# A change to a kernel

A Trainium2 kernel in Tile. Each change is traced through the code before it is run; then its result is given, and at the end why.

## The inputs

From the reference program:

~~~python
D_MODEL = 1024
BATCH = 1
SEQ = 512
DEPTH = 1
F32 = jnp.float32
EPS = 1e-6
MEM_LEN = 256
GRID_W = 64
CONV_W = 3
ML_HEADS = 4
ML_HEAD_DIM = 128
ML_WIDTH = ML_HEADS * ML_HEAD_DIM
ML_CHUNK = 64
NA_HEADS = 8
NA_HEAD_DIM = 64
NA_WIDTH = NA_HEADS * NA_HEAD_DIM
NA_WIN_ROWS_MAX = 8
NA_WIN_COLS = 16
XA_HEADS = 4
XA_HEAD_DIM = 128
XA_WIDTH = XA_HEADS * XA_HEAD_DIM
N_BRANCHES = 3
D_FF = 2816
IN_SPLITS = (ML_WIDTH, ML_WIDTH, ML_WIDTH, ML_WIDTH, 4 * ML_HEADS, 3 * NA_WIDTH, XA_WIDTH, N_BRANCHES * D_MODEL)
IN_WIDTH = sum(IN_SPLITS)
NEG_INIT = -1e30
kernel_name = "hybrid_mlstm_natten_memxattn_block"
_drawn_inputs = setup_inputs
def setup_inputs(seed: int = 0) -> dict:
    key = jax.random.key(seed)
    ks = jax.random.split(key, 24)
    def dense(k, shape, fan_in):
        return jax.random.normal(k, shape, F32) * (fan_in ** -0.5)
    def gain(k, shape):
        return 1.0 + 0.05 * jax.random.normal(k, shape, F32)
    def small(k, shape, scale):
        return scale * jax.random.normal(k, shape, F32)
    L = DEPTH
    return {
        "x": jax.random.normal(ks[0], (BATCH, SEQ, D_MODEL), F32),
        "mem": jax.random.normal(ks[1], (BATCH, MEM_LEN, D_MODEL), F32),
        "mix_norm_g": gain(ks[2], (L, D_MODEL)),
        "w_in": dense(ks[3], (L, D_MODEL, IN_WIDTH), D_MODEL),
        "b_ml_igate": small(ks[4], (L, 2, ML_HEADS), 0.1),
        "b_ml_fgate": jnp.linspace(3.0, 6.0, ML_HEADS, dtype=F32) + small(ks[5], (L, 2, ML_HEADS), 0.1),
        "w_ml_conv": dense(ks[6], (L, CONV_W, 2 * ML_WIDTH), CONV_W),
        "b_ml_conv": small(ks[7], (L, 2 * ML_WIDTH), 0.02),
        "ml_norm_g": gain(ks[8], (L, ML_WIDTH)),
        "na_rpb": small(ks[9], (L, NA_HEADS, 2 * NA_WIN_ROWS_MAX - 1, 2 * NA_WIN_COLS - 1), 0.1),
        "mem_norm_g": gain(ks[10], (L, D_MODEL)),
        "w_mem_kv": dense(ks[11], (L, D_MODEL, 2 * XA_WIDTH), D_MODEL),
        "b_merge_gate": small(ks[12], (L, N_BRANCHES * D_MODEL), 0.02),
        "w_br_ml": dense(ks[13], (L, ML_WIDTH, D_MODEL), ML_WIDTH),
        "w_br_na": dense(ks[14], (L, NA_WIDTH, D_MODEL), NA_WIDTH),
        "w_br_xa": dense(ks[15], (L, XA_WIDTH, D_MODEL), XA_WIDTH),
        "w_out": dense(ks[16], (L, D_MODEL, D_MODEL), D_MODEL),
        "ffn_norm_g": gain(ks[17], (L, D_MODEL)),
        "w_ffn_up": dense(ks[18], (L, D_MODEL, 2 * D_FF), D_MODEL),
        "w_ffn_conv": dense(ks[19], (L, CONV_W, D_FF), CONV_W),
        "b_ffn_conv": small(ks[20], (L, D_FF), 0.02),
        "w_ffn_down": dense(ks[21], (L, D_FF, D_MODEL), D_FF),
        "final_norm_g": gain(ks[22], (D_MODEL,)),
    }
def setup_inputs(seed=0):
    import zlib
    import numpy as np
    out = dict(_drawn_inputs(seed))
    spreads = {}
    factors = {'b_ml_igate': 36.913,
     'b_ml_conv': 8.0,
     'ml_norm_g': 14.486,
     'na_rpb': 26.037,
     'mem_norm_g': 8.0,
     'b_merge_gate': 8.0,
     'b_ffn_conv': 16.286,
     'ffn_norm_g': 4.592}
    for name, (base, spread) in spreads.items():
        noise = np.random.default_rng([zlib.crc32(name.encode()), seed]).standard_normal(out[name].shape)
        drawn = base * np.exp(spread * noise) if base else spread * noise
        out[name] = __import__('jax').numpy.asarray(drawn.astype(out[name].dtype))
    for name, factor in factors.items():
        out[name] = (out[name] * factor).astype(out[name].dtype)
    return out
~~~

## The kernel

This version passes the check below. Parts that the changes do not touch are left out, as marked.

~~~python
import math
from contextlib import ExitStack
import numpy as np
import concourse.bass as bass
import concourse.tile as tile
from concourse import mybir
from concourse.masks import make_identity
from concourse._compat import with_exitstack
F32 = mybir.dt.float32
F32R = mybir.dt.float32r
AF = mybir.ActivationFunctionType
ALU = mybir.AluOpType
AX = mybir.AxisListType
P = 128
S = 512
D = 1024
KT = D // P
NT = S // P
M = 256
DFF = 2816
FT = DFF // P
HF = FT // 2
HB = (HF + 1) // 2
Hf = S // 2
NU = 15
WARM = 14
RM, RB = 0.7, 1.25
RATE = 1.0
EPS = 1e-6
NEG = -1e30
BW = 1088
GAP = 16
HI256 = 48
HWD, HWT = 544, 576
UNIT = 2112
ROWS, GW = 8, 64
CW = (0, 8, 24, 32)
C_ML = (128.0 ** -0.5) / 4.0
XSC = 128.0 ** -0.5
GK = math.sqrt(2.0 / math.pi) * 0.044715
GC = 1.0 / 0.044715
TMC, TMK = (272, 512, 256), (4, 2, 4)
CUTS = ((0, 128, 256, 512, 1024), (0, 1024))
VEC = {}
# ... lines 45 to 49 left out
NVEC = _o
PRODUCTS = (("B11", "T3"), ("B21", "T2", "T1", "T4", "B22"))
QUARTERS = ("B11", "B12", "B21", "B22")
def block_list():
    L = []
    for i in range(4):
        L.append((("mlq", i), 1024))
    for f in range(4):
        L.append((("mlk", f), 1024))
    for c in range(3):
        for h in range(8 // TMK[c]):
            L.append((("tm", c, h), TMK[c] * TMC[c]))
    for n in ("xaq", "o", "memk", "memv", "naq", "nak"):
        for f in range(4):
            L.append(((n, f), 1024))
    for br in range(3):
        for fp in range(4):
            for f in (2 * fp, 2 * fp + 1) if br < 2 else range(8 if fp == 0 else 0):
                L.append((("g", br, f), 1024))
            L.append((("br", br, fp), 1024))
    for f in range(8):
        L.append((("out", f), 1024))
    for hh in range(2):
        for f in range(HF * hh, HF * (hh + 1)):
            L.append((("ua", f), 1024))
            L.append((("uu", f), 1024))
        for p in PRODUCTS[hh]:
            for i in range(HB):
                L.append((("dn", p, i), min(2, HF - 2 * i) * 512))
    return L
BLOCKS = block_list()
BINDEX = {}
# ... lines 82 to 88 left out
QSIZE = P * 512 * HF
QOFF = {}
for _n in QUARTERS:
    QOFF[_n] = _off
    _off += QSIZE
WTOTAL = _off
BCOLS = {n: (lambda k: P) for n in ("mlk", "o", "xaq", "memk", "naq", "nak", "g", "out", "ua", "uu")}
BCOLS.update({n: (lambda k: 512) for n in ("mlq", "memv", "dn")})
BCOLS["tm"] = lambda k: TMC[k[1]]
BCOLS["br"] = lambda k: 256
@with_exitstack
def hybrid_block(ctx, tc, xg, xT, memT, wflat, vecs, gbias, nabias, out):
    nc = tc.nc
    V, A, G, PE, SY = nc.vector, nc.scalar, nc.gpsimd, nc.tensor, nc.sync
    cp = ctx.enter_context(tc.tile_pool(name="cp", bufs=1))
    wp = ctx.enter_context(tc.tile_pool(name="wp", bufs=3))
    up = ctx.enter_context(tc.tile_pool(name="up", bufs=NU))
    sp = ctx.enter_context(tc.tile_pool(name="sp", bufs=7))
    tp = ctx.enter_context(tc.tile_pool(name="tp", bufs=2))
    mmp = ctx.enter_context(tc.tile_pool(name="mmp", bufs=4, space=bass.MemoryType.PSUM))
    atp = ctx.enter_context(tc.tile_pool(name="atp", bufs=4, space=bass.MemoryType.PSUM))
    dp = ctx.enter_context(tc.tile_pool(name="dp", bufs=1, space=bass.MemoryType.DRAM))
    uid = [0]
    def nm(s):
        uid[0] += 1
        return f"{s}_{uid[0]}"
    def unit(dt=F32):
        return up.tile([P, UNIT], dt, tag="unit", name=nm("u"))
    def scr(n=512):
        return sp.tile([P, S], F32, tag="scr", name=nm("s"))[:, :n]
    def tiny(n):
        return tp.tile([P, 32], F32, tag="tiny", name=nm("y"), bufs=12)[:, :n]
    def mmps():
        return mmp.tile([P, 512], F32, tag="mm", name=nm("mm"))
    def atps():
        return atp.tile([P, 512], F32, tag="at", name=nm("at"))
    wsum = {n: dp.tile([QSIZE], F32, name=f"wsum_{n}") for n in ("T1", "T2", "T3", "T4")}
    wide = lambda a: a.rearrange("(p n) -> p n", n=1024)
    quarter = lambda n: wsum[n] if n in wsum else wflat[QOFF[n]:QOFF[n] + QSIZE]
    def sum_steps():
        for d, n in (("T1", "B11"), ("T3", "B12")):
            A.dma_start(wide(wsum[d]), wide(quarter(n)))
            yield
        for d, n in (("T1", "B12"), ("T3", "B22")):
            G.dma_start(wide(wsum[d]), wide(quarter(n)), accum_op=ALU.add, max_dma_last_dim=8192)
            yield
        for d, n, m in (("T2", "T1", "B22"), ("T4", "T2", "B21")):
            G.dma_start(wide(wsum[d]), wide(quarter(n)))
            yield
            G.dma_start(wide(wsum[d]), wide(quarter(m)), accum_op=ALU.add, max_dma_last_dim=8192)
            yield
    sums = sum_steps()
    raws, split = {}, {}
    RAW_AHEAD, SPLIT_AHEAD = 3, 1
    st = {"raw": 0, "split": 0}
    def emit_raw(i):
        key, n = BLOCKS[i]
        _, off, _ = BINDEX[key]
        r = wp.tile([P, BW], F32, tag="raw", name=nm("wr"), bufs=3)
        raws[i] = r
        if i < 2:
            return [(r[:, a:b], wflat[off + P * a:off + P * b].rearrange("(p n) -> p n", p=P))
                    for a, b in zip(CUTS[i], CUTS[i][1:])]
        src = wflat
        if key[0] == "dn":
            src, off = (wsum[key[1]], off) if key[1] in wsum else (wflat, QOFF[key[1]] + off)
        SY.dma_start(r[:, :n], src[off:off + P * n].rearrange("(p n) -> p n", p=P))
    def halves(i):
        n, c = BLOCKS[i][1], BCOLS[BLOCKS[i][0][0]](BLOCKS[i][0])
        k = n // c
        k0 = k if n <= HWD else (k + 1) // 2
        return c, [(0, k0)] + ([(k0, k)] if k0 < k else [])
    def emit_split(i):
        key, n = BLOCKS[i]
        r = raws.pop(i)
        c, hs = halves(i)
        split[i] = []
        for a, b in hs:
            m = (b - a) * c
            h = wp.tile([P, HWT], F32R, tag="hi", name=nm("wh"), bufs=4)
            l = wp.tile([P, HWT], F32R, tag="lo", name=nm("wl"), bufs=4)
# ... lines 170 to 178 left out
            for k in range(a, b):
                q = slice((k - a) * c, (k - a + 1) * c)
                split[i].append((h[:, q], l[:, q]))
    def weights(key):
        i, _, n = BINDEX[key]
        while st["raw"] <= min(i + RAW_AHEAD, len(BLOCKS) - 1):
            emit_raw(st["raw"])
            st["raw"] += 1
        while st["split"] <= min(i + SPLIT_AHEAD, len(BLOCKS) - 1):
            emit_split(st["split"])
            st["split"] += 1
        return split.pop(i)
    def mm3(ps, lh, ll, rh, rl, start, stop):
        PE.matmul(ps, lh, rh, start=start, stop=False)
        PE.matmul(ps, lh, rl, start=False, stop=False)
        st["mm"] = PE.matmul(ps, ll, rh, start=False, stop=stop).ins
    def split_act(h, l, src, scale=1.0):
        A.activation(h, src, AF.Copy, scale=scale)
        V.scalar_tensor_tensor(l, src, scale, h.bitcast(F32), op0=ALU.mult, op1=ALU.subtract)
    vec = cp.tile([P, NVEC], F32, name="vec")
    gb = cp.tile([P, 16], F32, name="gbf")
    def vcol(name, i):
        o = VEC[name] + i
        return vec[:, o:o + 1]
    xk = []
    def load_x(k):
        if k < KT:
            t = scr()
            SY.dma_start(t, xT[k])
            xk.append(t)
    one = nc.const_aps.tensor(1.0, [P, 256], mybir.dt.bfloat16)
    pw = atps()
    for _ in range(WARM):
        PE.matmul(pw[:, :256], one[:, :P], one, start=True, stop=True)
    xgt = cp.tile([P, KT + S], F32, name="xgt")
# ... lines 214 to 231 left out
    A.activation(cp.tile([P, 2], F32, name="first"), nc.const_aps.tensor(1.0, [P, 2], F32), AF.Tanh)
    SY.dma_start(vec, vecs)
    cp.tile([P, GAP], F32, name="gap")
    ident = cp.tile([P, P], F32, name="ident")
    make_identity(nc, ident)
    ones = cp.tile([P, P], F32, name="ones")
    G.memset(ones, 1.0)
    onesr = cp.tile([P, P], F32R, name="onesr")
    G.memset(onesr.bitcast(F32), 1.0)
    nhalf = cp.tile([P, 16], F32, name="nhalf")
    G.memset(nhalf, -0.5)
    msk = []
    for d in range(2):
        sgn = 1 if d == 0 else -1
        m = cp.tile([P, P], F32, name=f"msk{d}")
        G.memset(m, 0.0)
        G.affine_select(out=m, in_=m, compare_op=ALU.is_ge, fill=NEG, base=0,
                        pattern=[[sgn, P]], channel_multiplier=-sgn)
        msk.append(m)
    pads = []
    for i in range(2):
        t = cp.tile([P, 514], F32, name=f"pad{i}")
# ... lines 254 to 256 left out
    mgbh = cp.tile([P, 24], F32, name="mgbh")
    V.tensor_scalar(mgbh, vec[:, VEC["mgb"]:VEC["mgb"] + 24], 0.5, None, op0=ALU.mult)
    ngh = cp.tile([P, 4], F32, name="ngh")
    V.tensor_scalar(ngh, vec[:, VEC["mlng"]:VEC["mlng"] + 4], 0.5, None, op0=ALU.mult)
    def two_parts(acc, ntok):
        h, l = [sp.tile([P, S], F32R, tag="scr", name=nm("s"))[:, :ntok] for _ in range(2)]
        A.activation(h, acc, AF.Copy)
        V.tensor_tensor(l, acc, h.bitcast(F32), op=ALU.subtract)
        return h, l
    def square_sums(parts, ntok):
        ps = atps()
        for i in range(2):
            st["mm"] = PE.matmul(ps[:, :ntok], onesr, parts[i], start=i == 0, stop=i == 1).ins
        return ps
    def rstd_cols(ps, ntok, tag, n=D):
        nt = ntok // P
        v, junk = tiny(nt), scr(P)
        for t in range(nt):
            V.tensor_tensor_reduce(junk, ps[:, t * P:(t + 1) * P], ident, 1.0 / n, 0.0, ALU.mult, ALU.add,
                                   accum_out=v[:, t:t + 1])
        col = cp.tile([P, nt], F32, name=f"rc_{tag}")
        st["pool"] = G.tensor_tensor(col, v, nhalf[:, :nt], op=ALU.pow).ins
        return col
    def rstd_wide(ps, ntok, tag, n=D):
        v, y = scr(ntok), scr(ntok)
        rb = cp.tile([P, ntok], F32, name=f"rb_{tag}", tag=f"rb{ntok}", bufs=1)
        A.activation(v, ps[:, :ntok], AF.Ln, scale=1.0 / n)
        A.activation(y, v, AF.Exp, scale=-0.5)
        V.scalar_tensor_tensor(v, ps[:, :ntok], -0.5 / n, y, op0=ALU.mult, op1=ALU.mult)
        V.tensor_tensor(v, v, y, op=ALU.mult)
        V.scalar_tensor_tensor(rb, v, 1.5, y, op0=ALU.add, op1=ALU.mult)
        return rb
    def row_parts(col, ntok):
        nt = ntok // P
        ch, cl = tp.tile([P, 32], F32R, tag="tiny", name=nm("y"), bufs=12)[:, :nt], tiny(nt)
        A.activation(ch, col, AF.Copy)
        V.tensor_tensor(cl, col, ch.bitcast(F32), op=ALU.subtract)
        dgs = []
        for c in (ch.bitcast(F32), cl):
            dg = sp.tile([P, S], F32R, tag="scr", name=nm("s"))[:, :ntok]
            for t in range(nt):
                V.tensor_scalar(dg[:, t * P:(t + 1) * P], ident, c[:, t:t + 1], None, op0=ALU.mult)
            dgs.append(dg)
        return dgs
    def rstd_row(col, ntok, tag):
        dgs = row_parts(col, ntok)
        pb = atps()
        for n, dg in enumerate(dgs):
            PE.matmul(pb[:, :ntok], onesr, dg, start=n == 0, stop=n == 1)
        rb = cp.tile([P, ntok], F32, name=f"rb_{tag}", tag=f"rb{ntok}", bufs=1)
        A.activation(rb, pb[:, :ntok], AF.Copy)
        return rb
    hx = [unit(F32R) for _ in range(4)]
    XH = [hx[k // 4 * 2][:, (k % 4) * S:(k % 4 + 1) * S] for k in range(KT)]
    XL = [hx[k // 4 * 2 + 1][:, (k % 4) * S:(k % 4 + 1) * S] for k in range(KT)]
    acc = cp.tile([P, S], F32, name="acc_x", tag="acc", bufs=1)
# ... lines 313 to 334 left out
    def x_low(h):
        V.scalar_tensor_tensor(XL[0][:, h], xk[0][:, h], xgt[:, 0:1], XH[0][:, h].bitcast(F32), op0=ALU.mult, op1=ALU.subtract)
    def x_square(k):
        if k == 0:
            A.activation(acc, xk[k], AF.Square)
        else:
            sq = scr()
            A.activation(sq, xk[k], AF.Square)
            V.scalar_tensor_tensor(acc, acc, EPS * D / P if k == 1 else 0.0, sq, op0=ALU.add, op1=ALU.add)
    norm = []
    late = []
    def flush():
        while late:
            late.pop(0)()
    def proj(key, XHs, XLs, n=S, at={}, ps=None):
        ws = weights(key)
        k0 = 0 if ps is None else 1
        if ps is None:
            ps = mmps()
        for k in range(k0, KT):
            mm3(ps[:, :n], ws[k][0], ws[k][1], XHs[k], XLs[k], k == 0, k == KT - 1)
            if k == 1:
                flush()
            if k in at:
                at[k]()
        return ps
    x_part(0)
# ... lines 362 to 396 left out
    rcc = cp.tile([P, NT], F32, name="rcc")
    V.tensor_scalar(rcc, rc, C_ML, None, op0=ALU.mult)
    npad = [0]
    def conv(ps, rbt, w, b, i, n):
        pad = pads[npad[0] % 2]
        npad[0] += 1
        V.tensor_tensor(pad[:, 1:513], ps, rbt, op=ALU.mult)
        t1 = scr()
        A.activation(t1, pad[:, 0:512], AF.Identity, scale=vcol(w, i), bias=vcol(b, i))
        V.scalar_tensor_tensor(t1, pad[:, 1:513], vcol(w, n + i), t1, op0=ALU.mult, op1=ALU.add)
        V.scalar_tensor_tensor(t1, pad[:, 2:514], vcol(w, 2 * n + i), t1, op0=ALU.mult, op1=ALU.add)
        return t1
    def silu2(dst, sl, c):
        th = scr()
        A.activation(th, c, AF.Tanh, scale=0.5)
        V.scalar_tensor_tensor(dst[:, sl], th, 1.0, c, op0=ALU.add, op1=ALU.mult)
# ... lines 413 to 419 left out
    MH = [mh_u[:, k * M:(k + 1) * M] for k in range(KT)]
    ML = [ml_u[:, k * M:(k + 1) * M] for k in range(KT)]
    macc = cp.tile([P, M], F32, name="acc_m")
    def mem_part(kp):
        t = scr()
        SY.dma_start(t.rearrange("p (k m) -> p k m", k=2), memT[:, 2 * kp:2 * kp + 2, :])
        sq = scr()
        A.activation(sq, t, AF.Square)
        for i in range(2):
            k = 2 * kp + i
            split_act(MH[k], ML[k], t[:, i * M:(i + 1) * M], vcol("mem_g", k))
            if k == 0:
                V.scalar_tensor_tensor(macc, sq[:, :M], EPS * D / P, sq[:, M:2 * M], op0=ALU.add, op1=ALU.add)
            elif k > 1:
                V.tensor_tensor(macc, macc, sq[:, i * M:(i + 1) * M], op=ALU.add)
    Gt = cp.tile([P, NT, 16], F32, name="Gt")
# ... lines 436 to 438 left out
    nav_d = dp.tile([S, 1024], F32R, name="nav_d")
    for c in range(3):
# ... lines 441 to 450 left out
        for t in range(NT):
# ... lines 452 to 458 left out
            if c > 0:
                nv = sp.tile([P, S], F32R, tag="scr", name=nm("nv"))[:, :512]
# ... lines 461 to 468 left out
    def load_vwin(hp):
        vw = unit(F32R)
        for b in range(4):
            for hf in range(2):
                i = 2 * b + hf
                for r in range(4):
                    G.dma_start(vw[r * 32:(r + 1) * 32, i * 256:(i + 1) * 256],
                                nav_v[hf, r, CW[b]:CW[b] + 32, hp * 256:(hp + 1) * 256])
        return vw
    ml = {}
    def ml_prep():
        gv = Gt.rearrange("p t (d k h) -> p t d k h", d=2, k=2)
        T4 = lambda a: a.rearrange("p (t d h) -> p t d h", t=4, d=2)
# ... lines 482 to 486 left out
        A.activation(e, af, AF.Exp, scale=-1.0)
        r = tiny(32)
        V.tensor_scalar(r, e, 2.0, None, op0=ALU.add)
        V.reciprocal(r, r)
        z = tiny(32)
        V.tensor_tensor(z, e, r, op=ALU.mult)
        z2 = tiny(32)
        V.tensor_tensor(z2, z, z, op=ALU.mult)
# ... lines 495 to 498 left out
        V.scalar_tensor_tensor(p, p, 1.0, z, op0=ALU.add, op1=ALU.mult)
        mn = tiny(32)
        V.tensor_scalar(mn, f, 0.0, None, op0=ALU.min)
        lf = cp.tile([P, 32], F32, name="lf")
        V.scalar_tensor_tensor(lf, p, -2.0, mn, op0=ALU.mult, op1=ALU.add)
        yield
        lfc = cp.tile([P, NT, 100], F32, name="lfc")
# ... lines 506 to 519 left out
        on = tp.tile([P, 2 * M], F32, tag="nab", name=nm("on"))
# ... lines 521 to 525 left out
        cu = tp.tile([P, 2 * M], F32, tag="nab", name=nm("cu"))
# ... lines 527 to 533 left out
        rd = dp.tile([2, 4, S], F32, name="rd")
# ... lines 535 to 545 left out
        em = cp.tile([P, NT, 36], F32, name="em")
        mc = cp.tile([P, NT, 36], F32, name="mc")
        A.activation(mc, pmv[:, :, 0:36], AF.Copy)
        A.activation(em, pmv[:, :, 0:36], AF.Exp, scale=-1.0)
        def spread():
# ... lines 551 to 554 left out
            tot = cp.tile([P, 4, 2, 4], F32, name="tot")
            V.tensor_copy(tot.rearrange("p t d h -> p (t d h)"), pt[:, :32])
            mh = cp.tile([P, 4, 2, 4], F32, name="mh")
            V.tensor_copy(mh.rearrange("p t d h -> p (t d h)"), pt[:, 64:96])
            V.tensor_tensor(tot, tot, mh, op=ALU.subtract)
            bi = cp.tile([P, 2, 4, 4], F32, name="bi")
            wt = cp.tile([P, 2, 4, 4], F32, name="wt")
            dec = cp.tile([P, 2, 2, 4], F32, name="dec")
# ... lines 563 to 569 left out
        ml.update(rd=rd, em=em)
        late.append(spread)
    def ml_all():
        yield from ml_prep()
        rd, em = ml["rd"], ml["em"]
        def load_R(h):
            R, rm = [], []
            for d in range(2):
                t = tp.tile([P, S], F32, tag="R", name=nm("R"), bufs=4)
                SY.dma_start(t, rd[d, h].partition_broadcast(P))
                R.append(t)
                rm.append(tp.tile([P, S], F32, tag="R", name=nm("R"), bufs=4))
            return R, rm
        def mask(R, rm):
            for d in range(2):
                with tc.issue_after(st["dve"]):
                    V.tensor_tensor(rm[d].rearrange("p (j c) -> p j c", j=4), R[d].rearrange("p (j c) -> p j c", j=4),
                                    msk[d].unsqueeze(1).to_broadcast([P, 4, P]), op=ALU.add)
        def keys(h):
# ... lines 589 to 595 left out
            C = u[:, 774:1548].rearrange("p (d c e) -> p d c e", d=2, c=3)
            def weigh():
                wt = ml["wt"]
                for d in range(2):
                    st["dve"] = V.tensor_tensor(wva[:, d], va[:, d:d + 3, h, 0:129],
                                                wt[:, d, d:d + 3, h:h + 1].to_broadcast([P, 3, 129]), op=ALU.mult).ins
# ... lines 602 to 620 left out
        def weights_J(h, J, R, rm):
# ... lines 622 to 626 left out
            E = tp.tile([P, 4, P], F32, tag="E", name=nm("E"))
# ... lines 628 to 637 left out
            return E, ps
        def values_J(h, J, E, ps, C, H, ss):
            js = slice(J * P, (J + 1) * P)
            pv = ps[:, :260].rearrange("p (d c) -> p d c", d=2)
# ... lines 642 to 654 left out
            A.activation(sq, H[:, js], AF.Square, accum_out=ss[:, J:J + 1])
        def normalise(H, ss):
            v = tiny(4)
            V.tensor_scalar(v, ss, 1.0 / 128.0, EPS, op0=ALU.mult, op1=ALU.add)
            rs = tiny(4)
            G.tensor_tensor(rs, v, nhalf[:, :4], op=ALU.pow)
            for J in range(NT):
                js = slice(J * P, (J + 1) * P)
                V.tensor_scalar(H[:, js], H[:, js], rs[:, J:J + 1], None, op0=ALU.mult)
        def emit_y(h, H):
            pt = atps()
            for J in range(NT):
                js = slice(J * P, (J + 1) * P)
                PE.transpose(pt[:, js], H[:, js], ident)
            y = scr()
            V.scalar_tensor_tensor(y, pt, ngh[:, h:h + 1], so[0][:, h * S:(h + 1) * S], op0=ALU.mult, op1=ALU.mult)
            hs = slice(h * S, (h + 1) * S)
            if not yml:
                yml.extend([unit(F32R), unit(F32R)])
            split_act(yml[0][:, hs], yml[1][:, hs], y)
        prev = None
        E = None
# ... lines 677 to 679 left out
        for h in range(4):
# ... lines 681 to 684 left out
            C = st_h[2]
            yield
            H = tp.tile([P, S], F32, tag="H", name=nm("H"), bufs=4)
            ss = tiny(4)
            mask(R, rm)
            E = weights_J(h, 0, R, rm)
            yield
            for J in range(1, NT):
# ... lines 693 to 697 left out
                E = E2
# ... lines 699 to 707 left out
    def na_all(nq, nk, vw0, yh, yl):
        QZ = [[tp.tile([P, S], F32R, tag="H", name=nm("QZ"), bufs=4) for _ in range(2)] for _ in range(2)]
# ... lines 710 to 712 left out
        def prep(hp):
            qn = nq[:, hp * S:(hp + 1) * S]
            kn = nk[:, hp * S:(hp + 1) * S]
            QL = QZ[hp % 2]
            QS, KS = [], []
            for e in range(2):
                own, oth = slice(64 * e, 64 * e + 64), slice(64 - 64 * e, 128 - 64 * e)
                q2 = tp.tile([P, S], F32R, tag="R", name=nm("QS"), bufs=4)
                k2 = tp.tile([P, S], F32R, tag="R", name=nm("KS"), bufs=4)
# ... lines 722 to 729 left out
        def bias_tile(i):
            bt = tp.tile([P, 2 * M], F32, tag="nab", name=nm("nab"))
            SY.dma_start(bt, nabias[i // 2, i % 2])
            return bt
        def scores(i, ops, bt):
            QS, KS, QL = ops
# ... lines 736 to 758 left out
        def transposes(i, sm):
# ... lines 760 to 763 left out
            for bl in range(2):
                w = tp.tile([P, 4, P], F32R, tag="E", name=nm("w")).rearrange("p a b -> p (a b)")
# ... lines 766 to 771 left out
        def values(i, pp, vw):
            e, bp = (i // 2) % 2, i % 2
            py = atps()
            for bl in range(2):
                for hf in range(2):
                    c = (2 * (2 * bp + bl) + hf) * 256 + e * P
                    PE.matmul(py[:, bl * 256:(bl + 1) * 256], vw[:, c:c + P], pp[bl][:, hf * 256:(hf + 1) * 256],
                              start=hf == 0, stop=hf == 1)
            return py
# ... lines 781 to 819 left out
    def xa_all(xq, mk, mv, yh, yl):
        rt = lambda: tp.tile([P, S], F32R, tag="R", name=nm("X"), bufs=4)
        vv = lambda a: a.rearrange("p (m c) -> p m c", m=2)
        def prep(h):
            q, k = (rt(), rt()), rt()
            split_act(q[0], q[1], xq[:, h * S:(h + 1) * S])
            k = (k[:, :M], k[:, M:])
            split_act(k[0], k[1], mk[:, h * M:(h + 1) * M])
            return q, k
        def prep_v(h):
            v = rt()
            v = (v[:, :M], v[:, M:])
            split_act(vv(v[0]), vv(v[1]), vv(mv)[:, :, h * P:(h + 1) * P])
            return v
# ... lines 834 to 852 left out
        def transposes(tq, sm, pT):
            pt = atps()
            for i in range(2):
                for hf in range(2):
                    PE.transpose(pt[:, (2 * hf + i) * P:(2 * hf + i + 1) * P],
                                 sm[:, i * M + hf * P:i * M + (hf + 1) * P], ident)
            for hf in range(2):
                ms = slice(tq * M, (tq + 1) * M)
                split_act(pT[hf][0][:, ms], pT[hf][1][:, ms], pt[:, hf * M:(hf + 1) * M])
        def values(h, v, pT):
            py = atps()
            for hf in range(2):
                vs = slice(hf * P, (hf + 1) * P)
                mm3(py, v[0][:, vs], v[1][:, vs], pT[hf][0], pT[hf][1], hf == 0, hf == 1)
            hs = slice(h * S, (h + 1) * S)
            split_act(yh[:, hs], yl[:, hs], py)
# ... lines 869 to 871 left out
        for h in range(4):
# ... lines 873 to 877 left out
            pT = [[sp.tile([P, S], F32R, tag="scr", name=nm("s"))[:, :S] for _ in range(2)] for _ in range(2)]
# ... lines 879 to 888 left out
    def step(n=1):
        quota[0] += n
        while quota[0] >= 1 and gens:
            try:
                next(gens[0])
                quota[0] -= 1
            except StopIteration:
                gens.pop(0)
        if not gens:
            quota[0] = 0.0
# ... lines 899 to 907 left out
    for f in range(4):
        ps = proj(("o", f), XH, XL)
        t = scr()
        V.tensor_tensor(t, ps, rb, op=ALU.mult)
        A.activation(t, t, AF.Tanh, scale=0.5)
        if f == 0:
            so.append(unit())
            msum = two_parts(macc, M)
        if f == 1:
            with tc.issue_after(st["mm"]):
                mps = square_sums(msum, M)
            mrb, mrc = rstd_wide(mps, M, "m"), rstd_cols(mps, M, "m")
        V.tensor_scalar(so[0][:, f * S:(f + 1) * S], t, 1.0, None, op0=ALU.add)
        if f % 2:
            next(sums)
# ... lines 923 to 925 left out
    for f in range(4):
        ps = proj(("memk", f), MH, ML, M)
        V.tensor_tensor(mk[:, f * M:(f + 1) * M], ps[:, :M], mrb, op=ALU.mult)
        if f == 1:
            next(sums)
        step(RM)
    pss = [mmps() for _ in range(2)]
    for i in range(4):
        if i == 1:
            next(sums)
        ws = weights(("memv", i))
        for t in range(2):
            tsl = slice(t * P, (t + 1) * P)
            for k in range(2):
                kk = 2 * i + k
                mm3(pss[t], MH[kk][:, tsl], ML[kk][:, tsl], ws[k][0], ws[k][1], kk == 0, kk == KT - 1)
        step(RM)
    for t in range(2):
        A.activation(mv[:, t * 512:(t + 1) * 512], pss[t], AF.Copy, scale=mrc[:, t:t + 1])
    nq, nk = unit(), unit()
    rv = lambda a: a.rearrange("p (r b c) -> p b r c", r=ROWS, b=4)
    for f in range(4):
        ps = proj(("naq", f), XH, XL)
        V.tensor_tensor(nq[:, f * S:(f + 1) * S].rearrange("p (b r c) -> p b r c", r=ROWS, b=4), rv(ps), rv(rb),
                        op=ALU.mult)
        if f % 3 == 0:
            next(sums)
        step(RB)
    for f in range(4):
        ps = proj(("nak", f), XH, XL)
        V.scalar_tensor_tensor(nk[:, f * S:(f + 1) * S], ps, 0.125, rb, op0=ALU.mult, op1=ALU.mult)
        if f % 2:
            next(sums)
        step(RB)
    mg = []
    mgv = lambda f: mg[f // 4][:, (f % 4) * S:(f % 4 + 1) * S]
    ys = {0: yml}
    tags = {0: ("ml_all",), 1: ("xa_all",), 2: ("na_all",)}
    def drain(names):
        while any(g.__name__ in names for g in gens):
            step(1)
# ... lines 967 to 975 left out
        def gate(f, t):
            ps = proj(("g", br, f), XH, XL, at={} if br else {3: lambda: step(RATE / 2)})
            V.tensor_tensor(t, ps, rb, op=ALU.mult)
            A.activation(t, t, AF.Tanh, scale=0.5, bias=mgbh[:, gi * 8 + f:gi * 8 + f + 1])
            step(1 if br else RATE / 2)
            return t
# ... lines 982 to 1007 left out
    GH = [mhu[k // 4 * 2][:, (k % 4) * S:(k % 4 + 1) * S] for k in range(KT)]
    GL = [mhu[k // 4 * 2 + 1][:, (k % 4) * S:(k % 4 + 1) * S] for k in range(KT)]
# ... lines 1010 to 1014 left out
    HH = [h2[k // 4 * 2][:, (k % 4) * S:(k % 4 + 1) * S] for k in range(KT)]
    HL = [h2[k // 4 * 2 + 1][:, (k % 4) * S:(k % 4 + 1) * S] for k in range(KT)]
    acc2 = cp.tile([P, S], F32, name="acc_2", tag="acc", bufs=1)
# ... lines 1018 to 1021 left out
        V.tensor_tensor(x2[f], ps, xr, op=ALU.add)
# ... lines 1023 to 1029 left out
    C = [unit(), unit()]
    def cv(t, f):
        o = t % 2 * D + f * S
        return C[t // 2][:, o:o + S]
    def turn(g):
        t, f = g % NT, g // NT
        pt = atps()
        for i in range(4):
            PE.transpose(pt[:, i * P:(i + 1) * P], x2[4 * f + i][:, t * P:(t + 1) * P], ident)
        A.activation(cv(t, f), pt, AF.Copy)
    pieces = [("R", 4), ("H", 4), ("nab", 2), ("E", 1)]
    r0 = [tp.tile([P, S], F32, tag=tag, name=nm("r"), **({} if n < 4 else {"bufs": 4})) for tag, k in pieces for n in [k] for _ in range(k)]
    one_, two_ = slice(0, Hf), slice(Hf, S)
    def parts():
        us = [unit(F32R) for _ in range(3)]
        at = lambda i: us[i // 8][:, i % 8 * Hf:(i % 8 + 1) * Hf]
        return [at(2 * k) for k in range(HF)], [at(2 * k + 1) for k in range(HF)]
    def product(name, ab, banks, first, hold=0, then={}):
        ah, al = ab
        ws = []
        for i in range(HB):
            ws += weights(("dn", name, i))
            if i == 0:
                flush()
            for g in then.get(i, ()):
                g()
            for k in range(2 * i, len(ws)):
                for t in range(2):
                    if k < HF - hold or t == 0:
                        tile_mm(ah[k], al[k], ws[k], banks[t], t, first and k == 0)
        for k in range(HF - hold, HF):
            tile_mm(ah[k], al[k], ws[k], banks[1], 1, first and k == 0)
    def tile_mm(ah, al, w, bank, t, start):
        ts = slice(t * P, (t + 1) * P)
        PE.matmul(bank, ah[:, ts], w[0], start=start, stop=False, skip_group_check=True)
        PE.matmul(bank, ah[:, ts], w[1], start=False, stop=False, skip_group_check=True)
        PE.matmul(bank, al[:, ts], w[0], start=False, stop=True, skip_group_check=True)
    def gather(banks, a, f, op):
        for t in range(2):
            c = cv(2 * a + t, f)
            V.tensor_tensor(c, c, banks[t], op=op)
    ss = [tiny(2) for _ in range(NT)]
    def squares(t, f):
        sq = scr()
        A.activation(sq, cv(t, f), AF.Square, scale=D ** -0.5, accum_out=ss[t][:, f:f + 1])
    def gain(t, f):
        G.tensor_tensor(cv(t, f), cv(t, f), gfin[:, f * S:(f + 1) * S], op=ALU.mult)
    def finish(t):
        col = tiny(1)
        v = tiny(1)
        V.tensor_scalar(v, ss[t][:, 0:1], EPS, ss[t][:, 1:2], op0=ALU.add, op1=ALU.add)
        G.tensor_tensor(col, v, nhalf[:, :1], op=ALU.pow)
        for f in range(2):
            A.activation(cv(t, f), cv(t, f), AF.Copy, scale=col)
        SY.dma_start(out[t * P:(t + 1) * P, :], C[t // 2][:, t % 2 * D:(t % 2 + 1) * D])
    for hh in range(2):
        if hh == 0:
            a11, s3 = parts(), parts()
        else:
            ru = [unit() for _ in range(3)]
            r1 = [ru[j // 4][:, j % 4 * S:(j % 4 + 1) * S] for j in range(HF)]
            a12, s1 = parts(), parts()
        for j in range(HF):
            f = HF * hh + j
            if f == 0:
                wa, wu = weights(("ua", f)), weights(("uu", f))
                pa, pu = mmps(), mmps()
                for k in range(KT):
# ... lines 1098 to 1107 left out
            else:
                pa = pa1 if f == 1 else proj(("ua", f), HH, HL)
                if 2 <= f < 10:
                    turn(f - 2)
            c = conv(pa, rb2, "ffw", "ffb", f, FT)
            sq = scr()
            A.activation(sq, c, AF.Square)
            V.scalar_tensor_tensor(sq, sq, GC, c, op0=ALU.add, op1=ALU.mult)
            A.activation(sq, sq, AF.Tanh, scale=GK)
            V.scalar_tensor_tensor(c, sq, 1.0, c, op0=ALU.add, op1=ALU.mult)
            G.tensor_tensor(c, c, rb2, op=ALU.mult)
            if f > 0:
                pu = pu1 if f == 1 else proj(("uu", f), HH, HL)
            r = (r1 if hh else r0)[j]
            V.tensor_tensor(r, pu, c, op=ALU.mult)
            if hh == 0:
                split_act(a11[0][j], a11[1][j], r[:, one_], 0.5)
                G.tensor_tensor(r[:, one_], r[:, one_], r[:, two_], op=ALU.subtract)
                late.append(lambda j=j, r=r: split_act(s3[0][j], s3[1][j], r[:, one_], 0.5))
            else:
                q = r0[j]
                split_act(a12[0][j], a12[1][j], r[:, one_], 0.5)
                G.tensor_tensor(q[:, two_], q[:, two_], r[:, two_], op=ALU.subtract)
                late.append(lambda j=j, q=q: split_act(s1[0][j], s1[1][j], q[:, two_], 0.5))
                G.tensor_tensor(q[:, one_], q[:, one_], r[:, two_], op=ALU.add)
                G.tensor_tensor(r[:, one_], r[:, one_], q[:, one_], op=ALU.subtract)
        if hh == 0:
            pa_, pd = [atps() for _ in range(2)], [mmps() for _ in range(2)]
            product("B11", a11, pa_, True)
            product("T3", s3, pd, True, then={0: [lambda: gather(pa_, 0, 0, ALU.add)]})
            late.append(lambda b=pd: (gather(b, 1, 0, ALU.add), gather(b, 1, 1, ALU.subtract)))
    pd, pc = [mmps() for _ in range(2)], [atps() for _ in range(2)]
    s2, gfin = parts(), unit()
    SY.dma_start(gfin[:, :D], gbias[16:].partition_broadcast(P))
    def slices(ab, src, cols, scale, i0=0):
        d = {}
        for j in range(HF):
            d.setdefault(min(i0 + j // 2, HB - 1), []).append(lambda j=j: split_act(ab[0][j], ab[1][j], src[j][:, cols], scale))
        return d
    def ready(f, *ts):
        for t in ts:
            squares(t, f)
            gain(t, f)
    def at(d, i, *fs):
        d.setdefault(i, []).extend(fs)
        return d
    product("B21", a12, pd, True, then=slices(s2, r0, one_, -0.5))
    a22 = parts()
    product("T2", s2, pa_, False, then=at(slices(a22, r1, two_, 0.5, 1), 1, lambda: gather(pd, 0, 0, ALU.add),
                                          lambda: ready(0, 0, 1)))
    s4 = parts()
    product("T1", s1, pc, True, then=at(slices(s4, r1, one_, 0.5, 1), 0, lambda: gather(pa_, 0, 1, ALU.subtract),
                                        lambda: gather(pa_, 1, 1, ALU.subtract)))
    product("T4", a22, pa_, False, then={0: [lambda: gather(pc, 1, 1, ALU.add), lambda: ready(1, 2, 3)]})
    product("B22", s4, pc, False, hold=3, then={0: [lambda: gather(pa_, 1, 0, ALU.add), lambda: ready(0, 2, 3),
                                                    lambda: finish(2), lambda: finish(3)]})
    for t in range(2):
        V.tensor_tensor(cv(t, 1), cv(t, 1), pc[t], op=ALU.add)
        if t == 0:
            squares(0, 1)
            gain(0, 1)
            finish(0)
    s0 = tiny(1)
    V.tensor_scalar(s0, ss[1][:, 0:1], EPS, None, op0=ALU.add)
    squares(1, 1)
    col = tiny(1)
    v = tiny(1)
    V.tensor_tensor(v, s0, ss[1][:, 1:2], op=ALU.add)
    G.tensor_tensor(col, v, nhalf[:, :1], op=ALU.pow)
    oa, ob = scr(), scr()
    A.activation(oa[:, :256], cv(1, 0)[:, :256], AF.Copy, scale=col)
    V.tensor_scalar(oa[:, 256:], cv(1, 0)[:, 256:], col, None, op0=ALU.mult)
    SY.dma_start(out[P:2 * P, :512], oa)
    V.scalar_tensor_tensor(ob[:, :256], cv(1, 1)[:, :256], col, gfin[:, S:S + 256], op0=ALU.mult, op1=ALU.mult)
    V.scalar_tensor_tensor(ob[:, 256:], cv(1, 1)[:, 256:], col, gfin[:, S + 256:D], op0=ALU.mult, op1=ALU.mult)
    A.dma_start(out[P:2 * P, 512:], ob)
def _tiles(a):
    return a.reshape(-1, P, a.shape[1]).transpose(1, 0, 2)
# ... lines 1186 to 1200 left out
    for key, n in BLOCKS:
# ... lines 1202 to 1241 left out
    wflat = np.concatenate(parts)
# ... lines 1243 to 1257 left out
        cols = CW[b] + kc
# ... lines 1259 to 1268 left out
def kernel(**inputs):
    import concourse.bacc as _bacc
    from concourse.bass_utils import run_bass_kernel_spmd as _run
    inp = {k: np.asarray(v) for k, v in inputs.items()}
    arrays = {k: np.ascontiguousarray(v) for k, v in _layout(inp).items()}
    nc = _bacc.Bacc("TRN2", target_bir_lowering=False, num_devices=1, dynamic_dma_scratch_size=8192)
    args = {k: nc.dram_tensor(k, v.shape, mybir.dt.from_np(v.dtype), kind="ExternalInput").ap() for k, v in arrays.items()}
    out = nc.dram_tensor("out", (S, D), F32, kind="ExternalOutput").ap()
    with tile.TileContext(nc) as tc:
        hybrid_block(tc, out=out, **args)
    r = _run(nc, [arrays], core_ids=[0])
    return r.results[0]["out"].reshape(1, S, D)
~~~

## The check

Each version is built for the chip and then run in the instruction-level simulator with its race detector on. The run must end, and the outputs must be finite and agree with the reference within bounds. A version can fail by a data race, a semaphore race, a deadlock, NaN or inf, wrong values, a read of memory that it has not written, or a refusal by the build. The simulator fills memory that was never written with NaN and refuses most reads of bytes that still belong to an earlier tile. Tile gives a tile its slot at its first write; tiles of one tag take their slots in the order in which the code first writes them, while other ready work may be reordered; a deadlock over slots is found when the kernel is built.

## Change 1, to the kernel above

~~~diff
--- before.py
+++ after.py
@@ -48,6 +48,7 @@
     VEC[_n] = _o
     _o += _w
 NVEC = _o
+SUMS = {"xaq": 0.5, "o": 0.5, "memk": 0.5, "naq": 0.5, "nak": 0.5, ("g", 0): 0.5, "out": 0.5, "ua": 0.5}
 PRODUCTS = (("B11", "T3"), ("B21", "T2", "T1", "T4", "B22"))
 QUARTERS = ("B11", "B12", "B21", "B22")
 def block_list():
@@ -87,6 +88,7 @@
     BINDEX[_k] = (_i, _off, _n)
     _off += P * _n
 QSIZE = P * 512 * HF
+QCUT = (0, P * 512 * 4, P * 512 * 8, QSIZE)
 QOFF = {}
 for _n in QUARTERS:
     QOFF[_n] = _off
@@ -122,22 +124,32 @@
         return mmp.tile([P, 512], F32, tag="mm", name=nm("mm"))
     def atps():
         return atp.tile([P, 512], F32, tag="at", name=nm("at"))
-    wsum = {n: dp.tile([QSIZE], F32, name=f"wsum_{n}") for n in ("T1", "T2", "T3", "T4")}
+    wsum = {(n, c): dp.tile([QCUT[c + 1] - QCUT[c]], F32, name=f"wsum_{n}_{c}") for n in PRODUCTS[0][1:] + PRODUCTS[1][1:4] for c in range(3)}
     wide = lambda a: a.rearrange("(p n) -> p n", n=1024)
-    quarter = lambda n: wsum[n] if n in wsum else wflat[QOFF[n]:QOFF[n] + QSIZE]
+    def quarter(n, c):
+        return wide(wsum[n, c] if (n, c) in wsum else wflat[QOFF[n] + QCUT[c]:QOFF[n] + QCUT[c + 1]])
     def sum_steps():
-        for d, n in (("T1", "B11"), ("T3", "B12")):
-            A.dma_start(wide(wsum[d]), wide(quarter(n)))
-            yield
-        for d, n in (("T1", "B12"), ("T3", "B22")):
-            G.dma_start(wide(wsum[d]), wide(quarter(n)), accum_op=ALU.add, max_dma_last_dim=8192)
-            yield
-        for d, n, m in (("T2", "T1", "B22"), ("T4", "T2", "B21")):
-            G.dma_start(wide(wsum[d]), wide(quarter(n)))
-            yield
-            G.dma_start(wide(wsum[d]), wide(quarter(m)), accum_op=ALU.add, max_dma_last_dim=8192)
-            yield
+        for d, n, m in (("T3", "B12", "B22"), ("T1", "B11", "B12"), ("T2", "T1", "B22"), ("T4", "T2", "B21")):
+            for i in range(6):
+                after = yield
+                c = i % 3
+                mark = G.tensor_copy(tiny(1), after[:, 0:1].bitcast(F32)).ins
+                with tc.issue_after(mark):
+                    if i < 3:
+                        G.dma_start(quarter(d, c), quarter(n, c))
+                    else:
+                        G.dma_start(quarter(d, c), quarter(m, c), accum_op=ALU.add, max_dma_last_dim=8192)
     sums = sum_steps()
+    next(sums)
+    nsum = [0.0]
+    def sum_step(rate, ws):
+        nsum[0] += rate
+        if nsum[0] >= 1:
+            nsum[0] -= 1
+            try:
+                sums.send(ws[0][1])
+            except StopIteration:
+                pass
     raws, split = {}, {}
     RAW_AHEAD, SPLIT_AHEAD = 3, 1
     st = {"raw": 0, "split": 0}
@@ -151,7 +163,8 @@
                     for a, b in zip(CUTS[i], CUTS[i][1:])]
         src = wflat
         if key[0] == "dn":
-            src, off = (wsum[key[1]], off) if key[1] in wsum else (wflat, QOFF[key[1]] + off)
+            c = key[2] // 2
+            src, off = (wsum[key[1], c], off - QCUT[c]) if (key[1], c) in wsum else (wflat, QOFF[key[1]] + off)
         SY.dma_start(r[:, :n], src[off:off + P * n].rearrange("(p n) -> p n", p=P))
     def halves(i):
         n, c = BLOCKS[i][1], BCOLS[BLOCKS[i][0][0]](BLOCKS[i][0])
@@ -348,6 +361,8 @@
             late.pop(0)()
     def proj(key, XHs, XLs, n=S, at={}, ps=None):
         ws = weights(key)
+        if (key[0], key[1]) in SUMS or key[0] in SUMS:
+            sum_step(SUMS.get(key[0]) or SUMS[key[:2]], ws)
         k0 = 0 if ps is None else 1
         if ps is None:
             ps = mmps()
@@ -918,21 +933,15 @@
                 mps = square_sums(msum, M)
             mrb, mrc = rstd_wide(mps, M, "m"), rstd_cols(mps, M, "m")
         V.tensor_scalar(so[0][:, f * S:(f + 1) * S], t, 1.0, None, op0=ALU.add)
-        if f % 2:
-            next(sums)
         step(RB)
     mkv = unit()
     mk, mv = mkv[:, 0:1024], mkv[:, 1024:2048]
     for f in range(4):
         ps = proj(("memk", f), MH, ML, M)
         V.tensor_tensor(mk[:, f * M:(f + 1) * M], ps[:, :M], mrb, op=ALU.mult)
-        if f == 1:
-            next(sums)
         step(RM)
     pss = [mmps() for _ in range(2)]
     for i in range(4):
-        if i == 1:
-            next(sums)
         ws = weights(("memv", i))
         for t in range(2):
             tsl = slice(t * P, (t + 1) * P)
@@ -948,14 +957,10 @@
         ps = proj(("naq", f), XH, XL)
         V.tensor_tensor(nq[:, f * S:(f + 1) * S].rearrange("p (b r c) -> p b r c", r=ROWS, b=4), rv(ps), rv(rb),
                         op=ALU.mult)
-        if f % 3 == 0:
-            next(sums)
         step(RB)
     for f in range(4):
         ps = proj(("nak", f), XH, XL)
         V.scalar_tensor_tensor(nk[:, f * S:(f + 1) * S], ps, 0.125, rb, op0=ALU.mult, op1=ALU.mult)
-        if f % 2:
-            next(sums)
         step(RB)
     mg = []
     mgv = lambda f: mg[f // 4][:, (f % 4) * S:(f % 4 + 1) * S]
@@ -1069,19 +1074,40 @@
             c = cv(2 * a + t, f)
             V.tensor_tensor(c, c, banks[t], op=op)
     ss = [tiny(2) for _ in range(NT)]
-    def squares(t, f):
+    def squares(src, t, f):
         sq = scr()
-        A.activation(sq, cv(t, f), AF.Square, scale=D ** -0.5, accum_out=ss[t][:, f:f + 1])
+        A.activation(sq, src, AF.Square, scale=D ** -0.5, accum_out=ss[t][:, f:f + 1])
     def gain(t, f):
         G.tensor_tensor(cv(t, f), cv(t, f), gfin[:, f * S:(f + 1) * S], op=ALU.mult)
-    def finish(t):
+    def ready(f, *ts):
+        for t in ts:
+            squares(cv(t, f), t, f)
+            gain(t, f)
+    def early(t, f):
+        v = tiny(1)
+        V.tensor_scalar(v, ss[t][:, f:f + 1], EPS, None, op0=ALU.add)
+        return v
+    def power(t, v, f):
         col = tiny(1)
-        v = tiny(1)
-        V.tensor_scalar(v, ss[t][:, 0:1], EPS, ss[t][:, 1:2], op0=ALU.add, op1=ALU.add)
-        G.tensor_tensor(col, v, nhalf[:, :1], op=ALU.pow)
-        for f in range(2):
-            A.activation(cv(t, f), cv(t, f), AF.Copy, scale=col)
+        V.tensor_tensor(col, ss[t][:, f:f + 1], v, op=ALU.add)
+        G.tensor_tensor(col, col, nhalf[:, :1], op=ALU.pow)
+        return col
+    def finish(t, v):
+        col = power(t, v, 0)
+        A.activation(cv(t, 0), cv(t, 0), AF.Copy, scale=col)
+        V.tensor_scalar(cv(t, 1), cv(t, 1), col, None, op0=ALU.mult)
         SY.dma_start(out[t * P:(t + 1) * P, :], C[t // 2][:, t % 2 * D:(t % 2 + 1) * D])
+    def split_half(ab, j, src, eng=V):
+        A.activation(ab[0][j], src, AF.Copy)
+        eng.tensor_tensor(ab[1][j], src, ab[0][j].bitcast(F32), op=ALU.subtract)
+    def slices(ab, src, cols, i0, eng=V):
+        d = {}
+        for j in range(HF):
+            d.setdefault(min(i0 + j // 2, HB - 1), []).append(lambda j=j: split_half(ab, j, src[j][:, cols], eng))
+        return d
+    def also(d, i, *fs):
+        d.setdefault(i, []).extend(fs)
+        return d
     for hh in range(2):
         if hh == 0:
             a11, s3 = parts(), parts()
@@ -1115,72 +1141,61 @@
             V.scalar_tensor_tensor(sq, sq, GC, c, op0=ALU.add, op1=ALU.mult)
             A.activation(sq, sq, AF.Tanh, scale=GK)
             V.scalar_tensor_tensor(c, sq, 1.0, c, op0=ALU.add, op1=ALU.mult)
-            G.tensor_tensor(c, c, rb2, op=ALU.mult)
+            (V if j == HF - 1 else G).tensor_tensor(c, c, rb2, op=ALU.mult)
             if f > 0:
                 pu = pu1 if f == 1 else proj(("uu", f), HH, HL)
-            r = (r1 if hh else r0)[j]
-            V.tensor_tensor(r, pu, c, op=ALU.mult)
-            if hh == 0:
-                split_act(a11[0][j], a11[1][j], r[:, one_], 0.5)
-                G.tensor_tensor(r[:, one_], r[:, one_], r[:, two_], op=ALU.subtract)
-                late.append(lambda j=j, r=r: split_act(s3[0][j], s3[1][j], r[:, one_], 0.5))
-            else:
-                q = r0[j]
-                split_act(a12[0][j], a12[1][j], r[:, one_], 0.5)
-                G.tensor_tensor(q[:, two_], q[:, two_], r[:, two_], op=ALU.subtract)
-                late.append(lambda j=j, q=q: split_act(s1[0][j], s1[1][j], q[:, two_], 0.5))
-                G.tensor_tensor(q[:, one_], q[:, one_], r[:, two_], op=ALU.add)
-                G.tensor_tensor(r[:, one_], r[:, one_], q[:, one_], op=ALU.subtract)
+            def gated(j=j, pu=pu, c=c):
+                r, q = (r1 if hh else r0)[j], r0[j]
+                V.scalar_tensor_tensor(r, pu, 0.5, c, op0=ALU.mult, op1=ALU.mult)
+                if hh == 0:
+                    split_half(a11, j, r[:, one_])
+                    G.tensor_tensor(r[:, one_], r[:, two_], r[:, one_], op=ALU.subtract)
+                    late.append(lambda: split_half(s3, j, r[:, one_]))
+                else:
+                    split_half(a12, j, r[:, one_])
+                    G.tensor_tensor(q[:, two_], q[:, two_], r[:, two_], op=ALU.subtract)
+                    late.append(lambda: split_half(s1, j, q[:, two_]))
+                    G.tensor_tensor(q[:, one_], q[:, one_], r[:, two_], op=ALU.subtract)
+                    G.tensor_tensor(r[:, one_], r[:, one_], q[:, one_], op=ALU.add)
+            if j < HF - 1:
+                gated()
         if hh == 0:
             pa_, pd = [atps() for _ in range(2)], [mmps() for _ in range(2)]
-            product("B11", a11, pa_, True)
-            product("T3", s3, pd, True, then={0: [lambda: gather(pa_, 0, 0, ALU.add)]})
-            late.append(lambda b=pd: (gather(b, 1, 0, ALU.add), gather(b, 1, 1, ALU.subtract)))
+            product("B11", a11, pa_, True, then={1: [gated]})
+            product("T3", s3, pd, True, then={1: [lambda: gather(pa_, 0, 0, ALU.add)]})
+            late.append(lambda b=pd: (gather(b, 1, 0, ALU.subtract), gather(b, 1, 1, ALU.add)))
     pd, pc = [mmps() for _ in range(2)], [atps() for _ in range(2)]
     s2, gfin = parts(), unit()
     SY.dma_start(gfin[:, :D], gbias[16:].partition_broadcast(P))
-    def slices(ab, src, cols, scale, i0=0):
-        d = {}
-        for j in range(HF):
-            d.setdefault(min(i0 + j // 2, HB - 1), []).append(lambda j=j: split_act(ab[0][j], ab[1][j], src[j][:, cols], scale))
-        return d
-    def ready(f, *ts):
-        for t in ts:
-            squares(t, f)
-            gain(t, f)
-    def at(d, i, *fs):
-        d.setdefault(i, []).extend(fs)
-        return d
-    product("B21", a12, pd, True, then=slices(s2, r0, one_, -0.5))
+    product("B21", a12, pd, True, then=also(slices(s2, r0, one_, 1), 1, gated))
     a22 = parts()
-    product("T2", s2, pa_, False, then=at(slices(a22, r1, two_, 0.5, 1), 1, lambda: gather(pd, 0, 0, ALU.add),
-                                          lambda: ready(0, 0, 1)))
+    product("T2", s2, pa_, False, then=also(slices(a22, r1, two_, 1, G), 1, lambda: gather(pd, 0, 0, ALU.add),
+                                            lambda: ready(0, 0, 1)))
     s4 = parts()
-    product("T1", s1, pc, True, then=at(slices(s4, r1, one_, 0.5, 1), 0, lambda: gather(pa_, 0, 1, ALU.subtract),
-                                        lambda: gather(pa_, 1, 1, ALU.subtract)))
-    product("T4", a22, pa_, False, then={0: [lambda: gather(pc, 1, 1, ALU.add), lambda: ready(1, 2, 3)]})
-    product("B22", s4, pc, False, hold=3, then={0: [lambda: gather(pa_, 1, 0, ALU.add), lambda: ready(0, 2, 3),
-                                                    lambda: finish(2), lambda: finish(3)]})
-    for t in range(2):
-        V.tensor_tensor(cv(t, 1), cv(t, 1), pc[t], op=ALU.add)
-        if t == 0:
-            squares(0, 1)
-            gain(0, 1)
-            finish(0)
-    s0 = tiny(1)
-    V.tensor_scalar(s0, ss[1][:, 0:1], EPS, None, op0=ALU.add)
-    squares(1, 1)
-    col = tiny(1)
-    v = tiny(1)
-    V.tensor_tensor(v, s0, ss[1][:, 1:2], op=ALU.add)
-    G.tensor_tensor(col, v, nhalf[:, :1], op=ALU.pow)
+    product("T1", s1, pc, True, then=also(slices(s4, r1, one_, 1, G), 1, lambda: gather(pa_, 0, 1, ALU.subtract),
+                                          lambda: gather(pa_, 1, 1, ALU.subtract)))
+    product("T4", a22, pa_, False, then={1: [lambda: gather(pc, 1, 1, ALU.add), lambda: ready(1, 2, 3)]})
+    vs = {}
+    def last_residual():
+        PE.matmul(pc[1], ident, cv(1, 1), start=False, stop=False, skip_group_check=True)
+    product("B22", s4, pc, False, hold=5, then={
+        1: [lambda: gather(pa_, 1, 0, ALU.add), lambda: ready(0, 2, 3)],
+        2: [lambda: vs.update({t: early(t, t < 2 and 0 or 1) for t in range(NT)})],
+        3: [last_residual, lambda: finish(2, vs[2])],
+        4: [lambda: finish(3, vs[3])]})
+    V.tensor_tensor(cv(0, 1), cv(0, 1), pc[0], op=ALU.add)
+    squares(cv(0, 1), 0, 1)
+    col = power(0, vs[0], 1)
+    V.tensor_scalar(cv(0, 0), cv(0, 0), col, None, op0=ALU.mult)
+    V.scalar_tensor_tensor(cv(0, 1), cv(0, 1), col, gfin[:, S:D], op0=ALU.mult, op1=ALU.mult)
+    SY.dma_start(out[:P, :], C[0][:, :D])
+    squares(pc[1], 1, 1)
+    col = power(1, vs[1], 1)
     oa, ob = scr(), scr()
-    A.activation(oa[:, :256], cv(1, 0)[:, :256], AF.Copy, scale=col)
-    V.tensor_scalar(oa[:, 256:], cv(1, 0)[:, 256:], col, None, op0=ALU.mult)
-    SY.dma_start(out[P:2 * P, :512], oa)
-    V.scalar_tensor_tensor(ob[:, :256], cv(1, 1)[:, :256], col, gfin[:, S:S + 256], op0=ALU.mult, op1=ALU.mult)
-    V.scalar_tensor_tensor(ob[:, 256:], cv(1, 1)[:, 256:], col, gfin[:, S + 256:D], op0=ALU.mult, op1=ALU.mult)
-    A.dma_start(out[P:2 * P, 512:], ob)
+    A.activation(oa, cv(1, 0), AF.Copy, scale=col)
+    A.dma_start(out[P:2 * P, :S], oa)
+    V.scalar_tensor_tensor(ob, pc[1], col, gfin[:, S:D], op0=ALU.mult, op1=ALU.mult)
+    SY.dma_start(out[P:2 * P, S:], ob)
 def _tiles(a):
     return a.reshape(-1, P, a.shape[1]).transpose(1, 0, 2)
 def _layout(inp):
~~~

### Trace

1. Hunks in order.
- `SUMS`, `QCUT`: rates per projection key; cuts of a weight-sum quarter into three chunks.
- `wsum`, `quarter`, `sum_steps`, `sum_step`: 12 DRAM tiles instead of 4; all sums on `G`, each behind a `G.tensor_copy` into a `tiny` tile under `issue_after`.
- `emit_raw`: picks chunk `key[2] // 2` and rebases the offset.
- `proj`: calls `sum_step`. The `next(sums)` calls in the o/memk/memv/naq/nak loops go.
- Tail helpers `squares`, `ready`, `early`, `power`, `finish`, `split_half`, `slices`, `also`: `tiny`, `scr`, the `C` units.
- FFN loop: the 0.5 moves into `r`, signs flip, and the last `gated` is deferred into a product.
- Products: new `then` positions, `hold=5`, `vs`, `last_residual` into `pc[1]`.
- Tail: rows 0 and 1 finish from `vs[0]`, `vs[1]`.

2. Chunk geometry. `QCUT` is (0, 262144, 524288, 720896), and `QSIZE` is 128·512·11 = 720896. The chunks hold 262144, 262144 and 196608 elements; by 1024 that gives 256, 256 and 192 rows, all whole. Block i starts at 2i·65536: i=2 is 262144 = `QCUT[1]`, and i=4 is 524288 = `QCUT[2]`. Block 5 ends at 655360 + 65536 = 720896. No block straddles a chunk. The names from `PRODUCTS[0][1:] + PRODUCTS[1][1:4]` are T3, T2, T1, T4, which is every sum used.

3. Are all sums issued before their blocks load? There are 4·6 = 24 sends. xaq, o, memk, naq and nak give 2 each if the unprinted xaq loop uses `proj` as the others do; gate branch 0 and `out` give 4 each, total 18. T3 is the first six, long before `("dn","T3",i)`. The `ua` calls through `proj` at f = 1..10 add 5, and the second half supplies the rest within a few j. T1, T2 and T4 load after that half, so their writers precede their readers in the code. The 24th send ends the generator, and `except StopIteration` absorbs it.

4. Does an accumulating DMA race its copy? The Trainium skill, on DMA, warns that nothing holds an accumulate's destination bytes in between, and asks for a wait on the earlier DMA's semaphore. Copy and accumulate name the same tile `wsum[d, c]`, so Tile records the dependence and emits the wait. T2 from T1 reads `wsum["T1", c]`, also a tracked tile. Three steps separate the two accesses, but the tracked dependence is what closes this.

5. `mark` reads `after[:, 0:1]`, column 0 of the low-part weight tile that the same block's matmuls consume, so it is written. Its `tiny` tile is never read and frees at once. GpSimd reads SBUF here, not PSUM.

6. Signs. `r` is now half the old value. T3's left factor becomes `two_ - one_`, the negative of the old, and its gathers swap to `subtract` for f=0 and `add` for f=1. In the second half `q[:, one_]` becomes (A21−A11)−A22 in halves; the old −0.5 scale of s2 gave the same. `r[:, one_] + q[:, one_]` equals the old A12−(A11−A21+A22). The algebra agrees.

7. Deferred `gated`, j=10. In B11 it runs at i=1 and writes `a11[..][10]`, used at i=5. It appends the s3 piece to `late`, and T3's i=0 `flush()` emits it before k=10. In B21 it follows the slices of j=0,1; the slice of j=10 lies at min(6,5)=5, after `gated`. The defaults bind `j`, `pu`, `c`, and `hh` still has the right value at both calls.

8. Does `hold=5` exhaust weight slots? Each dn block of 1024 columns takes two `hi` tiles, one per k; tag `hi` has four. k = 6..10 are held for bank 1: five tiles. The tile of k=10 needs the slot of k=6, whose last reader is the bank-1 matmul written after `k=10, t=0`. With strict PE order this would be a cycle. However, the bank-1 matmul of k=6 depends only on s4, its own weights and the chain on `pc[1]`, so it is ready while `k=10, t=0` is not. Tile may place ready work earlier. The cycle is therefore not forced.

9. `last_residual` multiplies fp32 `ident` by fp32 `cv(1, 1)` with `start=False`, adding the residual to `pc[1]`. `cv(1, 1)` was last changed by `gather(pa_, 0, 1, ALU.subtract)` in T1 and received no `gain`, since `ready(1, 2, 3)` covers only t=2,3. Both operands are 128 partitions and the output is one 512-column bank. T1's first matmul there started the bank, so the Trainium skill's rule on `has_written` makes this an add. `gather(pc, 1, 1, ALU.add)` is emitted in T4 before B22 extends the bank, and it reads T1 only.

10. `vs` is filled at B22, i=2, by `early(t, t < 2 and 0 or 1)`. By hand:
- t=0: `True and 0` is 0, and `0 or 1` is 1.
- t=1: the same, 1.
- t=2 and t=3: `False or 1` is 1.
So f is 1 for every t; the 0 is falsy and can never come out of the expression.

11. Who has written `ss[t][:, 1:2]` by then? For t=2,3 `ready(1, 2, 3)` in T4 did, and `finish` adds column 0, written by `ready(0, 2, 3)` at i=1. Those rows are right. For t=0,1 only `ready(0, 0, 1)` in T2 ran, and it writes column 0. Column 1 of `ss[0]` is first written by `squares(cv(0, 1), 0, 1)` after B22, and that of `ss[1]` by `squares(pc[1], 1, 1)` later still.

12. Can another writer or a reorder help? `ss = [tiny(2) for _ in range(NT)]` has no memset. The `V.tensor_scalar(v, ss[t][:, f:f + 1], EPS, ...)` read precedes the write in program order, so Tile keeps the later `accum_out` behind it. The slot comes from the 12-slot `tiny` rotation, whose columns were used by earlier tiles such as the 32-wide ones of `ml_prep`. The bytes of column 1 are thus either an earlier tile's or never written. The read fails at `early(0, 1)`, before any value of `vs[0]` reaches `power(0, vs[0], 1)`.

13. Remaining tail. `power` adds two `[P,1]` columns and raises on `G`, all in SBUF. Live `tiny` tiles are four of `ss`, four of `vs` and a few columns, within 12. `scalar_tensor_tensor(ob, pc[1], col, gfin...)` has one PSUM tensor input, within the VectorE limit that the Trainium skill gives.

14. Weighing: the sums, signs and deferred pieces close; the five held tiles are a risk that reordering resolves. The unwritten column read for t=0 lies on every schedule. The forecast is that the simulator refuses, or finds unwritten, the bytes of `ss[0][:, 1:2]` when `early` reads them.

Verdict before the run: it reads memory that it has not written, or goes out of bounds (chance of passing: 3 in 100).

### Result

The version read memory that it had not written, or went out of bounds.

~~~text
RuntimeError: Attempt to read data for sbuf tensor y_1092_5544 (id: 924) accessed memory that's potentially conflicting with
  - y_936_4767 (line 122, id: 792)
~~~

## Trying a fix

Steps 10 to 12 found this fault. y_1092_5544 is, by its y name, the tiny tile of ss[0] or ss[1]; its unwritten column 1 still belongs to y_936_4767, allocated at line 122. The repair must give column 0 for t below 2 and column 1 otherwise.

~~~diff
--- before.py
+++ after.py
@@ -1181,5 +1181,5 @@
     product("B22", s4, pc, False, hold=5, then={
         1: [lambda: gather(pa_, 1, 0, ALU.add), lambda: ready(0, 2, 3)],
-        2: [lambda: vs.update({t: early(t, t < 2 and 0 or 1) for t in range(NT)})],
+        2: [lambda: vs.update({t: early(t, 0 if t < 2 else 1) for t in range(NT)})],
         3: [last_residual, lambda: finish(2, vs[2])],
         4: [lambda: finish(3, vs[3])]})
~~~

Rows 0 and 1 now read column 0, written in T2, and power adds column 1 after its squares; rows 2 and 3 keep their written columns. No tile or instruction is added. What the stopped run may have hidden is the residual matmul into pc[1], the changed signs and the late sums; each agrees when recounted. The five held weight tiles got through the build, so a pass is likely. Chance of passing: 88 in 100.

The patched version passed the check.

The pass confirms that the new index cures the fault and that the kept `hold=5`, signs, chunk sums and deferred `gated` pass together; no hunk was tested alone, and the patched version was not run on a chip. Nothing is given up.

"by its y name" shows less: `nm("y")` names every tile that `tiny` makes and one in `row_parts`, so from the name alone `ss[0]` or `ss[1]` is only likely; that this one index edit cured the run bears it out. "must give ... column 1 otherwise" holds only while `finish` adds column 0.

## Why change 1 failed

The rule is the check's: most reads of bytes that still belong to an earlier tile are refused, and this one was. Which column is needed comes from the code. Before the change, `finish` read both columns in one instruction after both `squares`, and `s0` named column 0 outright.

A chip would be harmed: `power(0, vs[0], 1)` would add the leftover bytes to column 1 and drop column 0, and t=1 likewise, giving wrong scales for the first 256 output rows (not run).

The trace in hindsight. The forecast was right, and the cause too. Steps 10 and 11 decided it, and both hold: one evaluated the expression for each t, the other listed the writers of each column.

The result settles step 12's either-or on this run: the bytes were an earlier tile's. The patched version keeps `hold=5`, so step 8's five held tiles against four `hi` slots build and run. Step 8 leaned on reordering and on `emit_split`, partly left out. Step 3 rested on the unprinted xaq and `out` loops calling `proj`, and on the unprinted loop that calls `gate`, whose own `proj` call is printed. The signs, chunk sums and deferred `gated` stand unchanged in the patched version, and no second fault showed.

To carry over. When a change splits a two-part sum into an early and a late part chosen by an index expression, evaluate the expression for every index and check that the chosen column is already written; `cond and 0 or 1` never gives 0.
